# A change to a kernel

A Trainium2 kernel in raw Bass. Each change is traced through the code before it is run; then its result is given, and at the end why.

## The inputs

From the reference program:

~~~python
D_MODEL = 1024
BATCH = 1
SEQ = 256
DEPTH = 1
CHUNK = 64
N_META = 16
META_PAD = CHUNK - N_META
D_MIX = D_MODEL
GLA_HEADS = 4
GLA_VAL = D_MIX // 2
GLA_DV = GLA_VAL // GLA_HEADS
GLA_KEY = GLA_VAL // 2
GLA_DK = GLA_KEY // GLA_HEADS
GLA_GATE_RANK = 16
GLA_TAU = 16.0
SSD_INNER = D_MIX - GLA_VAL
SSD_HEADDIM = 64
SSD_HEADS = SSD_INNER // SSD_HEADDIM
SSD_GROUPS = 2
SSD_HEADS_PER_GROUP = SSD_HEADS // SSD_GROUPS
SSD_STATE = 128
SSD_CONV = 4
SSD_CONV_CH = SSD_INNER + 2 * SSD_GROUPS * SSD_STATE
IN_SPLITS = (GLA_KEY, GLA_KEY, GLA_VAL, GLA_VAL, GLA_GATE_RANK, SSD_INNER, SSD_CONV_CH, SSD_HEADS)
D_IN_PROJ = sum(IN_SPLITS)
N_EXPERTS = 32
TOP_K = 4
D_FF = D_MODEL
SWIGLU_LIMIT = 7.0
SWIGLU_ALPHA = 1.702
MOE_BLOCK = 256
DEEPNORM_ALPHA = (2.0 * DEPTH) ** 0.25
DEEPNORM_BETA = (8.0 * DEPTH) ** -0.25
LN_EPS = 1e-5
RMS_EPS = 1e-6
kernel_name = "hymba_gla_ssd_deepnorm_moe"
~~~

The reference program's inputs, by name, type and shape:

~~~text
x: float32 [1, 256, 1024]
meta_tokens: float32 [16, 1024]
ln_in_g: float32 [1024]
ln_in_b: float32 [1024]
w_in: float32 [1, 1024, 3096]
gla_w_a2: float32 [1, 16, 256]
gla_b_a: float32 [1, 256]
gla_norm_g: float32 [1, 512]
ssd_conv_w: float32 [1, 4, 1024]
ssd_conv_b: float32 [1, 1024]
ssd_dt_bias: float32 [1, 8]
ssd_a_log: float32 [1, 8]
ssd_d: float32 [1, 8]
ssd_norm_g: float32 [1, 512]
w_out: float32 [1, 1024, 1024]
ln1_g: float32 [1, 1024]
ln1_b: float32 [1, 1024]
router_w: float32 [1, 1024, 32]
router_b: float32 [1, 32]
moe_w_gate: float32 [1, 32, 1024, 1024]
moe_w_up: float32 [1, 32, 1024, 1024]
moe_b_gate: float32 [1, 32, 1024]
moe_b_up: float32 [1, 32, 1024]
moe_w_down: float32 [1, 32, 1024, 1024]
moe_b_down: float32 [1, 32, 1024]
ln2_g: float32 [1, 1024]
ln2_b: float32 [1, 1024]
~~~

## The kernel

This version passes the check below. Parts that the changes do not touch are left out, as marked.

~~~python
import concourse.bass as bass
from concourse import mybir
from contextlib import ExitStack
F32 = mybir.dt.float32
BF16 = mybir.dt.bfloat16
I32 = mybir.dt.int32
U32 = mybir.dt.uint32
ALU = mybir.AluOpType
ACT = mybir.ActivationFunctionType
AX_X = mybir.AxisListType.X
P = 128
D = 1024
KT = D // P
SEQ = 256
NT = SEQ // P
META = 16
TOK = META + SEQ
# ... lines 18 to 21 left out
SIN, SHD, SHEADS, SGRP, SST, NCONV = 512, 64, 8, 2, 128, 4
# ... lines 23 to 27 left out
LN_EPS, RMS_EPS = 1e-5, 1e-6
C_Q, C_K, C_V, C_OG, C_A1, C_Z = 0, 256, 512, 1024, 1536, 1552
C_XBC, C_DT = C_Z + SIN, C_Z + SIN + XBC
MH = (slice(0, META), slice(64, 64 + META))
MH1 = 64 + META
SR = 64 + GRANK + SHEADS
# ... lines 34 to 47 left out
U_XBC, U_K, U_V, U_Q, U_Z, U_OG, U_OUT = 0, 4, 5, 7, 8, 10, 12
def build(nc, x, meta, ln_in_g, ln_in_b, w_in, gla_w_a2, gla_b_a, gla_norm_g, ssd_conv_w, ssd_conv_b,
          ssd_dt_bias, ssd_a_log, ssd_d, ssd_norm_g, w_out, ln1_g, ln1_b, router_w, router_b,
          w_gate, w_up, b_gate, b_up, w_down, b_down, ln2_g, ln2_b, out):
    with ExitStack() as ctx:
        def sb(name, shape, dt=F32):
            return ctx.enter_context(nc.sbuf_tensor(name, shape, dt))
        def sem(name):
            return ctx.enter_context(nc.semaphore(name))
        ring = sb("ring", [P, RING, UW])
        arena = sb("arena", [P, 19392 + NT * D + HW])
        bank = [ctx.enter_context(nc.psum_tensor(f"bank{i}", [P, 512], F32)) for i in range(8)]
# ... lines 60 to 72 left out
        xh = cut(0, NT, D)
        metah = cut(2048, D, parts=META)
# ... lines 75 to 77 left out
        hT = cut(3072, KT, TOK)
        mixT = cut(3072, KT, SEQ)
        h1T = cut(3072, KT, SEQ)
# ... lines 81 to 91 left out
        cacc = cut(11648, 2, TOK)
        csig = cut(12192, 2, TOK)
# ... lines 94 to 98 left out
        prow = cut(16576, P, parts=72)
        w_a2e = cut(16704, GKEY, parts=SR)
        w_small = cut(16960, KT, 24)
        Ss = cut(17856, 3, SIN)
        sT = cut(17856, TOK, parts=SR)
        b_dn = arena[96:96 + NE, 13248:13248 + D]
        cg = [cut(at, D) for at in (11648, 10368)]
        rw = cut(12672, KT, NE)
# ... lines 107 to 128 left out
        rwb = cut(19136, KT * NE)
# ... lines 130 to 139 left out
        rank = cut(8160, 3 * NE, parts=1)
        xcount = cut(8256, 1, parts=1, dt=I32)
        xlist2 = cut(8260, 2, MAXX, parts=1, dt=I32)
        xlist = xlist2[:, 0, :]
        flag_e = cut(9344, 3, NE, parts=1)
# ... lines 145 to 151 stand in the diff
            for s in shape:
                n *= s
            v = small[:, o[0]:o[0] + n]
            o[0] += n
            if len(shape) == 2:
                v = v.rearrange("p (a b) -> p a b", a=shape[0])
            return v
# ... lines 159 to 164 stand in the diff
        alog = sm(SHEADS)
        dskip = sm(SHEADS)
        dt_x = sm(3, SHEADS)
        dt_a = sm(3, SHEADS)
        dt_b = sm(3, SHEADS)
        dt_c = sm(3, SHEADS)
        dt_w = sm(3, SHEADS)
        decs = sm(NCH, SHEADS)
        decg = sm(8)
        ssy, sso = sm(4), sm(8)
        rm, rr, rmt = sm(12), sm(12), sm(12)
        rry, rro = rr[:, 0:4], rr[:, 4:12]
        vnew = sm(3)
        gmax = sm(NT)
        gsum = sm(NT)
        eps = sm(1)
        gq = sm(2, 4)
        bq = sm(2, 4)
        ident = sb("ident", [P, P])
        tri = sb("tri", [P, P])
        residual = tri
        ones = sb("ones", [P, P])
# ... lines 187 to 200 stand in the diff
        dsum_ps, dsum_ok, wx_ok, y1_ok = sem("dsum_ps"), sem("dsum_ok"), sem("wx_ok"), sem("y1_ok")
        la_ps, la_sp, la_ok, D_ps, D_ok, kdec = sem("la_ps"), sem("la_sp"), sem("la_ok"), sem("D_ps"), sem("D_ok"), sem("kdec")
        k_ps, v_ps, v_ok, q_ps, q_ok = sem("k_ps"), sem("v_ps"), sem("v_ok"), sem("q_ps"), sem("q_ok")
        us_ps, Ss_ok, ug_ps, Sg_ok, y_ps, o_ps = sem("us_ps"), sem("Ss_ok"), sem("ug_ps"), sem("Sg_ok"), sem("y_ps"), sem("o_ps")
        z_ps, z_sig, z_ok, og_ps, og_sig = sem("z_ps"), sem("z_sig"), sem("z_ok"), sem("og_ps"), sem("og_sig")
        y_mid, ssq, rms_in, rms, mix_y, o_ok, mix_o = sem("y_mid"), sem("ssq"), sem("rms_in"), sem("rms"), sem("mix_y"), sem("o_ok"), sem("mix_o")
        mixT_ps, mixT_act, mixT_dve, wout_ps = sem("mixT_ps"), sem("mixT_act"), sem("mixT_dve"), sem("wout_ps")
        var1, rstd1, rstd_ok, cen, h1p_ok, cg_ok, bdn_ok = (sem("var1"), sem("rstd1"), sem("rstd_ok"), sem("cen"), sem("h1p_ok"), sem("cg_ok"),
                                                            sem("bdn_ok"))
        h1T_ps, h1T_ok, rw_ok, rbb_ps, rbb_ok, logit_ps = sem("h1T_ps"), sem("h1T_ok"), sem("rw_ok"), sem("rbb_ps"), sem("rbb_ok"), sem("logit_ps")
        top_ok, gexp, mask_ok, pos_ps, gate_ok, GT_ps, GT_ok = (sem("top_ok"), sem("gexp"), sem("mask_ok"), sem("pos_ps"), sem("gate_ok"),
                                                                sem("GT_ps"), sem("GT_ok"))
        count_ps, sel0_ok, oh_ok, xT_dve = sem("count_ps"), sem("sel0_ok"), sem("oh_ok"), sem("xT_dve")
        iota_ok, residual_ok, bparts_ok, list_ok = sem("iota_ok"), sem("residual_ok"), sem("bparts_ok"), sem("list_ok")
        sel_ok, selG_ok, gath_ps, xT_ok, selT_ps, selGT_ok = sem("sel_ok"), sem("selG_ok"), sem("gath_ps"), sem("xT_ok"), sem("selT_ps"), sem("selGT_ok")
        g_ps, u_ps, a_ok, sig_ok, u_ok, as_ok, hid_ok = sem("g_ps"), sem("u_ps"), sem("a_ok"), sem("sig_ok"), sem("u_ok"), sem("as_ok"), sem("hid_ok")
        hidT_ps, hidT_ok, d_ps, yd_ok = sem("hidT_ps"), sem("hidT_ok"), sem("d_ps"), sem("yd_ok")
        scat = [sem(f"scat{t}") for t in range(NT)]
        var2, rstd2, fin = sem("var2"), sem("rstd2"), sem("fin")
        def linker(eng, s):
            n = [0]
            def link(ins):
                n[0] += 1
                ins.then_inc(s, 1)
                eng.wait_ge(s, n[0])
# ... lines 226 to 237 left out
        def w_unit(n):
            return ring[:, n // 2, (n % 2) * HW:(n % 2 + 1) * HW].rearrange("p (k n) -> p k n", k=KT)
# ... lines 240 to 243 left out
        def natural(v):
            return v.rearrange("p (q s a k) -> p q a s k", a=2, s=P, k=2)
        def row_group(v, kt):
            return shuffled(v)[:, kt // RPP, kt % RPP // 2, :, kt % 2]
        def ring_at(it, i):
# ... lines 249 to 268 stand in the diff
                    sp.dma_start(w_a2e[0:GRANK, :], gla_w_a2[0]).then_inc(small_in, 16)
                    sp.dma_start(w_a2e[64:64 + GRANK, :], gla_w_a2[0]).then_inc(small_in, 16)
                    sp.dma_start(w_a2e[24:25, :], gla_b_a).then_inc(small_in, 16)
                    sp.dma_start(dtb, ssd_dt_bias.broadcast_to([P, SHEADS])).then_inc(small_in, 16)
                    sp.dma_start(alog, ssd_a_log.broadcast_to([P, SHEADS])).then_inc(small_in, 16)
                    sp.dma_start(dskip, ssd_d.broadcast_to([P, SHEADS])).then_inc(small_in, 16)
            sp.dma_start(lnbc[:, 0, :], ln_in_g.rearrange("(a n) -> a n", a=1).broadcast_to([P, D])).then_inc(lnin_in, 16)
            sp.dma_start(lnbc[:, 1, :], ln_in_b.rearrange("(a n) -> a n", a=1).broadcast_to([P, D])).then_inc(lnin_in, 16)
# ... lines 277 to 283 stand in the diff
                sp.dma_start(unit_dst(spare[h]), half_src(NE - UNROLL, h // 2, h % 2)).then_inc(spare_in, 16)
            load_spare(0)
            def experts(it):
                first = isinstance(it, int) and it == 0
                for i in range(UPE * UNROLL):
# ... lines 289 to 294 left out
                    if first and i == U_OUT // 2:
# ... lines 296 to 338 left out
        def _(pool):
            link = linker(pool, pool_step)
            link(nc.gpsimd.memset(ident[:, :], 0.0))
            nc.gpsimd.affine_select(out=ident[:, :], in_=ident[:, :], compare_op=ALU.not_equal, fill=1.0,
                                    base=0, pattern=[[-1, P]], channel_multiplier=1).then_inc(consts, 1)
            nc.gpsimd.memset(ones[:, :], 1.0).then_inc(consts, 1)
            link(nc.gpsimd.memset(tri[:, :], 1.0 / TAU))
# ... lines 346 to 351 stand in the diff
                    dst, at = cacc[:, c % 2, :], slice(0, TOK)
                else:
                    dst, at = CT[:, c - 6, :], slice(META, TOK)
                nc.gpsimd.tensor_tensor(dst, cacc[:, c % 2, at], csig[:, c % 2, at], ALU.mult).then_inc(silu, 1)
            pool.wait_ge(small_in, 128)
# ... lines 357 to 363 left out
            pool.wait_ge(hT_ps, KT)
            for t in range(NT):
                link(nc.gpsimd.tensor_tensor(xh[:, t, :], xh[:, t, :], lnbc[:, 0, :], ALU.mult))
                ins = nc.gpsimd.tensor_tensor(xh[:, t, :], xh[:, t, :], lnbc[:, 1, :], ALU.add)
# ... lines 368 to 388 left out
            by_row = lambda v: v.unsqueeze(2).broadcast_to([P, KT, NE])
            link(nc.gpsimd.tensor_tensor(rwb[:, :].rearrange("p (k e) -> p k e", k=KT), rw[:, :, :], by_row(pcol[:, 64:72]), ALU.mult))
            nc.gpsimd.tensor_tensor(rw[:, :, :], rw[:, :, :], by_row(pcol[:, 56:64]), ALU.mult)
            for n in (4 * NE, 2 * NE, NE):
                ins = nc.gpsimd.tensor_tensor(rwb[:, 0:n], rwb[:, 0:n], rwb[:, n:2 * n], ALU.add)
                if n > NE:
                    link(ins)
            ins.then_inc(rw_ok, 1)
        @block.scalar
# ... lines 398 to 414 stand in the diff
                b = bank[7] if c % 2 == 0 else bank[3]
                dst, at = (xs, c * P) if c < 4 else (Bt, (c - 4) * P)
                nc.scalar.activation(dst[:, 0:NT, at:at + P], b[:, 0:2 * P].rearrange("p (t n) -> p t n", t=NT), ACT.Copy)
                nc.scalar.activation(dst[0:META, 2, at:at + P], b[0:META, 2 * P:3 * P], ACT.Copy).then_inc(cT_ok, 1)
            for c in range(XC):
# ... lines 420 to 426 left out
            nc.scalar.activation(sT[0:24, :], bank[0][0:24, 0:TOK], ACT.Copy)
            nc.scalar.activation(sT[64:SR, :], bank[0][64:SR, 0:TOK], ACT.Copy).then_inc(sT_ok, 1)
# ... lines 429 to 431 left out
            link(nc.scalar.activation(alog, alog, ACT.Exp))
            link(nc.scalar.activation(flat(dt_a), flat(dt_x), ACT.Abs))
            link(nc.scalar.activation(flat(dt_a), flat(dt_a), ACT.Exp, scale=-1.0))
            nc.scalar.activation(flat(dt_b), flat(dt_a), ACT.Ln, bias=1.0).then_inc(dt_e, 1)
# ... lines 436 to 440 left out
            link(nc.scalar.activation(tmpf, tmpf, ACT.Exp, scale=-1.0))
            for m in MH:
                link(nc.scalar.activation(expD[m, :], expD[m, :], ACT.Exp, scale=-1.0))
            link(nc.scalar.activation(tmpf, tmpf, ACT.Ln, bias=1.0))
            for m in MH:
                ins = nc.scalar.activation(expD[m, :], expD[m, :], ACT.Ln, bias=1.0)
            ins.then_inc(la_sp, 1)
            act.wait_ge(dsum_ps, 1)
            nc.scalar.activation(flat(dt_w[:, 0:NT, :]), bank[6][:, 0:16], ACT.Exp, scale=TAU)
            nc.scalar.activation(dt_w[0:META, 2, :], bank[6][0:META, 16:24], ACT.Exp, scale=TAU)
            nc.scalar.activation(flat(decs), bank[6][:, 32:64], ACT.Exp).then_inc(dsum_ok, 1)
            act.wait_ge(D_ps, 1)
            nc.scalar.activation(tmpf, bank[2][:, :], ACT.Exp)
            for m in MH:
                nc.scalar.activation(expD[m, :], bank[0][m, 0:HK], ACT.Exp)
            nc.scalar.activation(decg, bank[0][:, GKEY:GKEY + 8], ACT.Exp, scale=1.0 / TAU).then_inc(D_ok, 1)
            act.wait_ge(h_ok, NT)
            act.dma_start(lnbc[:, 0, :], ln1_g.broadcast_to([P, D])).then_inc(ln1_in, 16)
            act.dma_start(lnbc[96:96 + NE, 1, :], ln1_b.broadcast_to([NE, D])).then_inc(ln1_in, 16)
            act.dma_start(gq, ln1_g[0].rearrange("(q s k) -> s q k", q=2, k=4)).then_inc(ln1_in, 16)
            act.dma_start(bq, ln1_b[0].rearrange("(q s k) -> s q k", q=2, k=4)).then_inc(ln1_in, 16)
# ... lines 462 to 469 left out
            nc.scalar.activation(qT[:, :, :].rearrange("p a n -> p (a n)"), bank[5][:, :], ACT.Copy, scale=GDK ** -0.5).then_inc(q_ok, 1)
# ... lines 471 to 496 left out
            inv_sqrt(rm, rr, rms_in, 1, rms)
# ... lines 498 to 516 left out
            nc.scalar.preload_act_table_set("natural_log_exp_and_others")
            for t in range(NT):
                act.wait_ge(var1, t + 1)
                link(nc.scalar.activation(rstd[:, t:t + 1], mv[:, t, 1:2], ACT.Ln, bias=eps[:, 0:1]))
                nc.scalar.activation(rstd[:, t:t + 1], rstd[:, t:t + 1], ACT.Exp, scale=-0.5).then_inc(rstd1, 1)
# ... lines 522 to 526 left out
                for q in range(2):
                    ins = nc.scalar.activation(shuffled(h1p[:, t, :])[:, q, :, :, :], natural(xh[:, t, :])[:, q, :, :, :], ACT.Copy,
                                               scale=rstd[:, t:t + 1])
                ins.then_inc(h1p_ok, 1)
            act.wait_ge(top_ok, 1)
            for t in range(NT):
                ins = nc.scalar.activation(exps[:, t, :], logit[:, t, :], ACT.Exp, bias=gmax[:, t:t + 1])
            ins.then_inc(gexp, 1)
            act.wait_ge(ln1_in, 64)
            def xT_evac(g, half, b, dst, done, upto=4):
# ... lines 537 to 539 left out
                for k in range(upto):
                    ins = nc.scalar.activation(dst[:, k, :], b[:, k * P:(k + 1) * P], ACT.Identity, bias=bq[:, half, k:k + 1],
                                               scale=gq[:, half, k:k + 1])
                ins.then_inc(xT_ok, 1)
            def tile(n, par, first, second, ahead, tail):
                act.wait_ge(a_ok, n + 1)
                nc.scalar.activation(s_c, a_c, ACT.Sigmoid, scale=SALPHA).then_inc(sig_ok, 1)
# ... lines 547 to 575 left out
            inv_sqrt(vtmp[:, 0:NT], rstd[:, 0:NT], var2, 1, rstd2)
# ... lines 577 to 579 left out
            act.wait_ge(out_done, 16 * 2 * NT)
        @block.tensor
        def _(pe):
            link = linker(pe, pe_step)
            mm = nc.tensor.matmul
# ... lines 585 to 609 stand in the diff
                if c == 0:
                    pe.wait_ge(pcol_ok, 1)
                if c >= 2:
                    pe.wait_ge(cT_ok, c - 1)
                src = cacc[:, c % 2, :]
                for t in range(NT):
                    tr(b[:, t * P:(t + 1) * P], src[:, META + t * P:META + (t + 1) * P], ident[:, :])
                tr(b[0:META, 2 * P:3 * P], src[:, 0:META], ident[:, :]).then_inc(cT_ps, 1)
            for c in range(XC):
                n = U_XBC + c // 2
                pe.wait_ge(w_landed[n], 16)
# ... lines 621 to 626 stand in the diff
                if c >= 2:
                    c_transposes(c - 2)
            pe.wait_ge(small_in, 128)
            for kt in range(KT):
                r = 64 * (kt % 2)
                ins = mm(bank[0][r:r + 24, 0:TOK], w_small[:, kt, :], hT[:, kt, :], start=kt < 2, stop=kt >= KT - 2)
            ins.then_inc(sT_ps, 1)
            def token_major(outs, n):
                for t in range(NT):
                    for kt in range(KT):
                        ins = mm(outs[t], hT[:, kt, META + t * P:META + (t + 1) * P], wslot(n, kt), start=kt == 0, stop=kt == KT - 1)
                return ins
            def meta_rows(dst, cols, slots):
                for kt in range(KT):
                    for m, (n, a) in zip(MH, slots):
                        ins = mm(dst[m, :], hT[:, kt, 0:META], wslot(n, kt, a, a + cols), start=kt == 0, stop=kt == KT - 1)
                return ins
            pe.wait_ge(w_landed[U_K], 16)
# ... lines 645 to 648 left out
            for dst, a, m in ((bank[1][:, 0:8], META, P), (bank[1][:, 8:16], META + P, P), (bank[1][0:META, 16:24], 0, META)):
                mm(dst, sT[:, a:a + m], ident[0:SR, GRANK:24], start=True, stop=False)
                ins = mm(dst, sT[:, a:a + m], ident[0:SR, 64 + GRANK:SR], start=False, stop=True)
            ins.then_inc(dtT_ps, 1)
            for t in range(NT):
                mm(bank[2][:, t * 256:(t + 1) * 256], sT[:, META + t * P:META + (t + 1) * P], w_a2e[:, :], start=True, stop=True)
            for g, m in enumerate(MH):
                ins = mm(bank[0][m, 0:HK], sT[:, 0:META], w_a2e[:, g * HK:(g + 1) * HK], start=True, stop=True)
            ins.then_inc(la_ps, 1)
            pe.wait_ge(w_landed[U_V], 16)
# ... lines 659 to 662 left out
            for t in range(NT):
                mm(bank[6][:, t * 8:(t + 1) * 8], tri[:, :], dt_c[:, t, :], start=True, stop=True)
            mm(bank[6][0:META, 16:24], tri[0:META, 0:META], dt_c[0:META, 2, :], start=True, stop=True)
            for c in (0, 2, 1, 3):
# ... lines 667 to 669 left out
                ins = mm(bank[6][:, 32 + c * 8:40 + c * 8], ones[r:r + CHUNK, :], dt_c[r:r + CHUNK, c // 2, :], start=True, stop=True)
            ins.then_inc(dsum_ps, 1)
            pe.wait_ge(la_ok, 1)
            for t in range(NT):
                mm(bank[2][:, t * 256:(t + 1) * 256], tri[:, :], la[:, t, :], start=True, stop=True)
            mm(bank[0][MH[0], 0:HK], tri[MH[0], MH[0]], la_m[MH[0], :], start=True, stop=True)
            for c in (0, 2, 1, 3):
                r = CHUNK * (c % 2)
                if c == 1:
                    link(ins)
                    mm(bank[0][MH[1], 0:HK], tri[MH[1], MH[1]], la_m[MH[1], :], start=True, stop=True)
                for i in range(2):
                    ins = mm(bank[0][:, GKEY + i * 4 + c:GKEY + i * 4 + c + 1], la[r:r + CHUNK, c // 2, i * P:(i + 1) * P],
                             ones[r:r + CHUNK, 0:1], start=True, stop=True)
            ins.then_inc(D_ps, 1)
            pe.wait_ge(w_landed[U_V + 1], 16)
            n = U_V + 1
            for dst, at in ((bank[5], META), (bank[7], META + P)):
                for kt in range(KT):
                    ins = mm(dst[:, 256:512], hT[:, kt, at:at + P], wslot(n, kt), start=kt == 0, stop=kt == KT - 1)
# ... lines 690 to 693 left out
            def ssd_update(c):
                b = bank[ssd_banks[c]]
                for g in range(SGRP):
                    if c == 0:
                        k, w = Bt[0:META, 2, g * SST:(g + 1) * SST], xs[0:META, 2, g * 256:(g + 1) * 256]
# ... lines 699 to 701 left out
                    ins = mm(b[:, g * 256:(g + 1) * 256], k, w, start=True, stop=True)
# ... lines 703 to 706 left out
            pe.wait_ge(w_landed[U_Q], 16)
            pe.wait_ge(v_ok, 1)
            for i in range(2):
                for kt in range(KT):
                    ins = mm(bank[5][:, i * SEQ:(i + 1) * SEQ], wslot(U_Q, kt, i * P, (i + 1) * P), hT[:, kt, META:TOK],
                             start=kt == 0, stop=kt == KT - 1)
            ins.then_inc(q_ps, 1)
            pe.wait_ge(v_ok, 3)
            def gla_update(c):
                b, at = (bank[7], 0) if c == 0 else (bank[3] if c % 2 else bank[2], ((c - 1) // 2) * 256)
                for h in range(GH):
# ... lines 718 to 726 left out
                    ins = mm(dst, kk, vv, start=True, stop=True)
# ... lines 728 to 739 left out
            for hf in range(2):
                n = U_Z + hf
                pe.wait_ge(w_landed[n], 16)
                for t in range(NT):
                    for kt in range(KT):
                        ins = mm(bank[(0, 5)[t]][:, hf * 256:(hf + 1) * 256], hT[:, kt, META + t * P:META + (t + 1) * P], wslot(n, kt),
# ... lines 746 to 753 stand in the diff
                b = bank[(4, 1)[(c - 1) // 2]]
                for g in range(SGRP):
                    ins = mm(b[r:r + CHUNK, g * 256:(g + 1) * 256], CT[:, g, (c - 1) * CHUNK:c * CHUNK], Ss[:, c % 3, g * 256:(g + 1) * 256],
                             start=True, stop=True)
                ins.then_inc(y_ps, 1)
            pe.wait_ge(silu, XC)
            pe.wait_ge(Ss_ok, 3)
            def gla_out(hb):
                for c in range(1, NCH + 1):
                    r = CHUNK * ((c - 1) % 2)
                    t = (c - 1) // 2
                    for i in range(2):
                        q = qT[64 * hb:64 * hb + 64, i, (c - 1) * CHUNK:c * CHUNK]
                        ins = mm(bank[3 - hb][r:r + CHUNK, t * 256 + i * GDV:t * 256 + (i + 1) * GDV], q,
# ... lines 768 to 775 left out
            def mix_transposes(b, src, kts):
                for j, kt in enumerate(kts):
                    for t in range(NT):
                        at = (kt % 4) * P
                        ins = tr(b[:, j * SEQ + t * P:j * SEQ + (t + 1) * P], src[:, t, at:at + P], ident[:, :])
                ins.then_inc(mixT_ps, 1)
            for hf in range(2):
                n = U_OG + hf
                pe.wait_ge(w_landed[n], 16)
                for t in range(NT):
                    for kt in range(KT):
                        ins = mm(bank[(6, 7)[t]][:, hf * 256:(hf + 1) * 256], hT[:, kt, META + t * P:META + (t + 1) * P], wslot(n, kt),
# ... lines 788 to 795 stand in the diff
            def out_part(t, kts, nb, first):
                b = bank[((1, 4), (2, 3))[t][nb]]
                for kt in kts:
                    ins = mm(b[:, :], mixT[:, kt, t * P:(t + 1) * P],
                             ring[:, U_OUT // 2 + nb, :].rearrange("p (a k n) -> p a k n", a=2, k=KT)[:, :, kt, :],
# ... lines 801 to 803 left out
            def h1_transposes(t):
                pe.wait_ge(cen, t + 1)
                for half in range(2):
                    b = bank[((0, 5), (6, 7))[t][half]]
                    for j in range(4):
                        kt = half * 4 + j
                        ins = tr(b[:, j * P:(j + 1) * P], xh[:, t, kt * P:(kt + 1) * P], ident[:, :])
                    ins.then_inc(h1T_ps, 1)
            def logits(t, half):
                pe.wait_ge(h1T_ok, 2 * t + half + 1)
                for kt in range(4 * half, 4 * half + 4):
                    ins = mm(bank[(4, 2)[t]][:, 0:NE], h1T[:, kt, t * P:(t + 1) * P], rw[:, kt, :], start=kt == 0, stop=kt == KT - 1)
                if half:
# ... lines 817 to 824 stand in the diff
            pe.wait_ge(mix_o, 2)
            mix_transposes(bank[6], og, (0, 1))
            mix_transposes(bank[7], og, (2, 3))
            for nb in range(2):
                out_part(1, (4, 5, 6, 7), nb, True)
# ... lines 830 to 837 left out
            mm(bank[1][:, 0:NE], ones[:, :], rwb[:, 0:NE], start=True, stop=True).then_inc(rbb_ps, 1)
# ... lines 839 to 847 left out
            mm(bank[5][:, 0:NE], tri_b[:, :], maskb[:, 0, :], start=True, stop=True).then_inc(pos_ps, 1)
            mm(bank[3][:, 0:NE], ones_b[:, :], maskb[:, 0, :], start=True, stop=False)
# ... lines 850 to 853 left out
            mm(bank[3][:, 0:NE], tri_b[:, :], maskb[:, 1, :], start=False, stop=True).then_inc(pos_ps, 1)
            def counts():
                for t in range(NT):
                    ins = mm(bank[5][0:1, 0:NE], ones_b[:, 0:1], maskb[:, t, :], start=t == 0, stop=t == 1)
                ins.then_inc(count_ps, 1)
            def gate_transposes():
                pe.wait_ge(gate_ok, 1)
                for t in range(NT):
                    ins = mm(bank[7][96:96 + NE, t * P:(t + 1) * P], gate[:, t, :], ident[:, :], start=True, stop=True)
                ins.then_inc(GT_ps, 1)
            def bias_sums():
                pe.wait_ge(GT_ok, 1)
                pe.wait_ge(bdn_ok, 1)
                for t in range(NT):
                    for h in range(2):
                        mm(bank[2 * t + h][:, :], GT[:, t * P:(t + 1) * P], b_dn[:, h * 512:(h + 1) * 512], start=False, stop=False,
                           skip_group_check=True)
            def gather_part(t, half, banks):
                for k in range(4):
                    ins = mm(banks[k][:, k * P:(k + 1) * P], row_group(h1p[:, t, :], 4 * half + k), sel[:, t, :],
                             start=t == 0 and (k == 0 or banks[k] is not banks[k - 1]), stop=t == 1, skip_group_check=True)
                return ins
            def gather(g, pair, half, b):
                pe.wait_ge(sel_ok, pair + 1)
                for k in range(4):
                    for t in range(NT):
                        ins = mm(b[:, k * P:(k + 1) * P], row_group(h1p[:, t, :], 4 * half + k), sel[:, t, :], start=t == 0, stop=t == 1)
                ins.then_inc(gath_ps, 1)
            def scatter(n, t, par):
                pe.wait_ge(selGT_ok, n + 1)
                pe.wait_ge(yd_ok, n + 1)
                for h in range(2):
                    ins = mm(bank[2 * t + h][:, :], selGT[par][h * SL:(h + 1) * SL, t * P:(t + 1) * P], y_s[h * SL:(h + 1) * SL, :],
                             start=False, stop=False, skip_group_check=True)
                ins.then_inc(scat[t], 1)
            def tile(n, par, first, unit_at, arrived, pp, gathers, scatters):
                def hidden(m, b, free, done):
# ... lines 891 to 894 left out
                    for h in range(2):
                        mm(b[h * SL:(h + 1) * SL, :], oh[:, par, :], bparts[:, m, h * 512:(h + 1) * 512], start=True, stop=False)
                    for q in range(UPM):
                        arrived(UPM * m + q)
                        for k in range(RPP):
# ... lines 900 to 902 left out
                            for h in range(2):
                                ins = mm(b[h * SL:(h + 1) * SL, :], (xA[pp], xB)[q][:, k, par * SL:(par + 1) * SL],
                                         unit_at(UPM * m + q, k)[:, h * 512:(h + 1) * 512], start=False, stop=kt == KT - 1)
# ... lines 906 to 915 left out
                for t in range(NT):
                    ins = tr(bank[6][:, t * P:(t + 1) * P], selG[:, par, t, :], ident[:, :])
# ... lines 918 to 928 left out
                for c in range(4):
                    ins = tr(bank[4][:, c * P:(c + 1) * P], row_group(u_c, c), ident[:, :])
# ... lines 931 to 935 left out
                for q in range(UPM):
                    arrived(2 * UPM + q)
                    for k in range(RPP):
                        kt = RPP * q + k
                        for h in range(2):
                            ins = mm(bank[6][h * SL:(h + 1) * SL, :], hidT[:, kt % 4, (kt // 4) * SL:(kt // 4 + 1) * SL],
                                     unit_at(2 * UPM + q, k)[:, h * 512:(h + 1) * 512], start=kt == 0, stop=kt == KT - 1)
                    ins.then_inc(d_ps if q == UPM - 1 else unit_used, 1)
            def experts(it):
                for k in range(UNROLL):
# ... lines 946 to 948 left out
                    def arrived(u):
                        at = ring_at(it, UPE * k + u)
                        if at is None:
                            pe.wait_ge(spare_in, 16 * 2 * SPARE)
# ... lines 953 to 995 left out
        def _(dve):
            link = linker(dve, dve_step)
            ts = nc.vector.tensor_scalar
            tt = nc.vector.tensor_tensor
# ... lines 1000 to 1040 stand in the diff
                    dve.wait_ge(cT_ps, c - 1)
                acc, b = cacc[:, c % 2, :], bank[4 + c % 3]
                link(ts(acc, b[:, 0:TOK], pcol[:, 16 + c:17 + c], pcol[:, 48 + c:49 + c], ALU.mult, ALU.add))
                for j in range(1, NCONV):
                    ins = stt(acc, b[:, j:j + TOK], pcol[:, 16 + 8 * j + c:17 + 8 * j + c], acc, ALU.mult, ALU.add)
                    if j < NCONV - 1:
# ... lines 1047 to 1050 left out
            tt(dt_x[:, 0:NT, :], bank[1][:, 0:16].rearrange("p (t n) -> p t n", t=NT),
               dtb.unsqueeze(1).broadcast_to([P, NT, SHEADS]), ALU.add)
            tt(dt_x[0:META, 2, :], bank[1][0:META, 16:24], dtb[0:META, :], ALU.add).then_inc(dtx_ok, 1)
            dve.wait_ge(dt_e, 1)
            link(ts(dt_c, dt_a, 1.0, None, ALU.add))
            link(ts(dt_w, dt_c, -1.0, None, ALU.add))
            link(tt(dt_w, dt_a, dt_w, ALU.subtract))
            link(nc.vector.reciprocal(dt_c, dt_c))
            link(tt(dt_w, dt_w, dt_c, ALU.mult))
            link(tt(dt_b, dt_b, dt_w, ALU.add))
            link(stt(dt_x, dt_x, 0.0, dt_b, ALU.max, ALU.add))
            stt(dt_c, dt_x, -1.0, alog.unsqueeze(1).broadcast_to([P, 3, SHEADS]), ALU.mult, ALU.mult).then_inc(dt_ok, 1)
            dve.wait_ge(la_sp, 1)
            stt(la[:, :, :].rearrange("p t n -> p (t n)"), bank[2][:, :], 0.0, tmp[:, :, :].rearrange("p t n -> p (t n)"), ALU.min, ALU.subtract)
            for m in MH:
                ins = stt(la_m[m, :], bank[0][m, 0:HK], 0.0, expD[m, :], ALU.min, ALU.subtract)
# ... lines 1067 to 1069 left out
            link(tt(dt_w[0:META, 2, :], dt_w[0:META, 2, :], dt_x[0:META, 2, :], ALU.mult))
            dve.wait_ge(y1_ok, 1)
            for t, m in ((0, P), (1, P), (2, META)):
# ... lines 1073 to 1082 left out
            def ssd_scan(c):
                dve.wait_ge(us_ps, c + 1)
                if c == 0:
                    copy(Ss[:, 0, :], bank[1][:, :]).then_inc(Ss_ok, 1)
# ... lines 1087 to 1093 left out
                tt(new, new, bank[ssd_banks[c]][:, :], ALU.add).then_inc(Ss_ok, 1)
# ... lines 1095 to 1097 left out
            copy(Sg[:, 0, :, :].rearrange("p a n -> p (a n)"), bank[7][:, 0:2 * GDV]).then_inc(Sg_ok, 1)
            for c in range(1, NCH + 1):
# ... lines 1100 to 1102 left out
                for i in range(2):
                    ins = stt(Sg[:, c, i, :], Sg[:, c - 1, i, :], decg[:, i * 4 + c - 1:i * 4 + c], b[:, at + i * GDV:at + (i + 1) * GDV],
                              ALU.mult, ALU.add)
# ... lines 1106 to 1111 left out
            for t in range(NT):
                dve.wait_ge(y_ps, 2 * t + 2)
                link(tt(y1[:, t, :], y1[:, t, :], bank[(4, 1)[t]][:, :], ALU.add))
# ... lines 1115 to 1117 left out
            link(ts(rm[:, 0:4], ssy, 1.0 / 256, RMS_EPS, ALU.mult, ALU.add))
            ts(rm[:, 4:12], sso, 1.0 / GDV, RMS_EPS, ALU.mult, ALU.add).then_inc(rms_in, 1)
            dve.wait_ge(rms, 1)
            dve.wait_ge(rms_in, 1)
            refine(rr, rm, rmt)
            dve.wait_ge(normg_in, 32)
            for t in range(NT):
                for g in range(SGRP):
                    at = slice(g * 256, (g + 1) * 256)
                    ins = stt(z_t[:, t, at], y1[:, t, at], rry[:, 2 * t + g:2 * t + g + 1], normg[:, GVAL + g * 256:GVAL + (g + 1) * 256],
                              ALU.mult, ALU.mult)
                ins.then_inc(mix_y, 1)
            for t in range(NT):
                for h in range(GH):
                    ins = stt(o_n[:, t, h * GDV:(h + 1) * GDV], bank[3 - h % 2][:, t * 256 + (h // 2) * GDV:t * 256 + (h // 2 + 1) * GDV],
# ... lines 1133 to 1140 left out
            copy(mixT[:, 2:4, :].rearrange("p a n -> p (a n)"), bank[7][:, :]).then_inc(mixT_dve, 1)
            dve.wait_ge(bias_in, 96)
            link(copy(bparts[:, :, :], braw[:, :, :]))
            for n in (2 * NE, NE):
                link(tt(braw[0:n, :, :], braw[0:n, :, :], bparts[0:n, :, :], ALU.subtract))
                ins = copy(bparts[0:n, :, :], braw[0:n, :, :])
# ... lines 1147 to 1151 left out
            stt(b_dn, lnbc[96:96 + NE, 1, :], DN_ALPHA, b_dn, ALU.mult, ALU.add).then_inc(bdn_ok, 1)
            dve.wait_ge(h_ok, NT)
            def add_mix(t, nb):
                dve.wait_ge(wout_ps, 2 * t + nb + 1)
                at = slice(nb * 512, (nb + 1) * 512)
                link(stt(xh[:, t, at], xh[:, t, at], DN_ALPHA, bank[((1, 4), (2, 3))[t][nb]][:, :], ALU.mult, ALU.add))
                return nc.vector.bn_stats(stats[:, nb, :], xh[:, t, at])
            def centre(t):
                nc.vector.bn_aggr(mv[:, t, :], stats[:, :, :]).then_inc(var1, 1)
                dve.wait_ge(var1, t + 1)
                ts(xh[:, t, :], xh[:, t, :], mv[:, t, 0:1], None, ALU.subtract).then_inc(cen, 1)
                link(ts(vtmp[:, t:t + 1], mv[:, t, 1:2], LN_EPS, None, ALU.add))
# ... lines 1164 to 1170 left out
            def scaled(t):
                dve.wait_ge(cen, t + 1)
                stt(cg[t][:, :], xh[:, t, :], rstd[:, t:t + 1], lnbc[:, 0, :], ALU.mult, ALU.mult).then_inc(cg_ok, 1)
# ... lines 1174 to 1194 left out
            tt(rbb[:, :], bank[1][:, 0:NE], rb, ALU.add).then_inc(rbb_ok, 1)
# ... lines 1196 to 1201 left out
            ts(gmax, top8[:, :, 0], -1.0, None, ALU.mult).then_inc(top_ok, 1)
            place(1).then_inc(sel_ok, 1)
            ts(oh[:, 0, :], ones[0:96, 0:SL], eid[0:96, 0:1], None, ALU.mult).then_inc(oh_ok, 1)
# ... lines 1205 to 1230 left out
            def weigh(done, e, par, j=0):
# ... lines 1232 to 1234 left out
                if not isinstance(e, int) or e:
                    ts(oh[:, par, :], ones[0:96, 0:SL], eid[0:96, column(e)], None, ALU.mult).then_inc(oh_ok, 1)
# ... lines 1237 to 1246 left out
            copy(xcount, rank[:, 3 * NE - 1:3 * NE]).then_inc(list_ok, 1)
            def tile(n, par, first, after, pair):
# ... lines 1249 to 1253 left out
                ts(shuffled(a_c)[:, 0, :, :, :], natural(bank[4][:, :])[:, 0, :, :, :], LIMIT, None, ALU.min).then_inc(a_ok, 1)
# ... lines 1255 to 1257 left out
                ts(shuffled(u_c)[:, 0, :, :, :], natural(bank[5][:, :])[:, 0, :, :, :], LIMIT, -LIMIT, ALU.min, ALU.max).then_inc(u_ok, 1)
# ... lines 1259 to 1262 left out
                stt(u_c, u_c, 1.0, a_c, ALU.add, ALU.mult).then_inc(hid_ok, 1)
# ... lines 1264 to 1266 left out
                copy(y_s, bank[6][:, :]).then_inc(yd_ok, 1)
# ... lines 1268 to 1276 left out
            with dve.If(nx > 0):
# ... lines 1278 to 1290 left out
                copy(xlist2[:, :, :], xlf[:, :, :]).then_inc(list_ok, 1)
# ... lines 1292 to 1305 left out
            ts(vtmp[:, 0:NT], mv[:, 0:NT, 1], LN_EPS, None, ALU.add).then_inc(var2, 1)
# ... lines 1307 to 1314 left out
            for t in range(NT):
                for h in range(2):
                    at = slice(h * 512, (h + 1) * 512)
                    stt(z2[:, t, at], z2[:, t, at], rstd[:, t:t + 1], lnbc[:, 1, at], ALU.mult, ALU.add).then_inc(fin, 1)
# ... lines 1319 to 1334 left out
~~~

## The check

Each version is built for the chip and then run in the instruction-level simulator with its race detector on. The run must end, and the outputs must be finite and agree with the reference within bounds. A version can fail by a data race, a semaphore race, a deadlock, NaN or inf, wrong values, a read of memory that it has not written, or a refusal by the build. The simulator fills memory that was never written with NaN and refuses most reads of bytes that still belong to an earlier tile. The race detector takes semaphore waits and drains, with what follows from them, as order. Queue order serves between TensorE's matmuls and transposes, except in the row-tile case below; on another engine it does not order a compute instruction's write after an earlier compute instruction's read, whatever the distance. It also counts as data races, when nothing orders them, two engines on one PSUM bank and 32-partition quadrant, reads included; two matmuls from different row tiles of one tiling mode into one bank and quadrant; and two Pool instructions in which different Q7 cores both read or both write the same 16 partitions, the cores being counted from each operand's start partition. A wait on an engine's compute instruction covers its earlier compute instructions. Most reads of SBUF or PSUM bytes last written under another tensor's name are refused, padding included.

## Change 1, to the kernel above

~~~diff
--- before.py
+++ after.py
@@ -145,7 +145,7 @@
         flag_j = cut(9440, 3, NE, parts=1)
         xlf = cut(9536, 2, MAXX, parts=1)
         xscr = cut(9568, 3 * NE, parts=1)
-        small = sb("small", [P, 352])
+        small = sb("small", [P, 356])
         o = [0]
         def sm(*shape):
             n = 1
@@ -159,6 +159,7 @@
         stats = sm(2, 6)
         mv = sm(3, 2)
         rstd = sm(3)
+        nmr = sm(3)
         vtmp = sm(3)
         pcol = sm(72)
         dtb = sm(SHEADS)
@@ -187,14 +188,14 @@
         x_in = [sem(f"x_in{t}") for t in range(NT)]
         meta_in, params_in, small_in, lnin_in, normg_in = sem("meta_in"), sem("params_in"), sem("small_in"), sem("lnin_in"), sem("normg_in")
         ln1_in, ln2_in, bias_in, late_in, out_done = sem("ln1_in"), sem("ln2_in"), sem("bias_in"), sem("late_in"), sem("out_done")
-        w_landed = [sem(f"w_landed{n}") for n in range(16)]
+        w_landed = [sem(f"w_landed{n}") for n in range(12)]
         landed = [sem(f"landed{s}") for s in range(RING)]
-        spare_in = sem("spare_in")
+        spare_in, wout_in = sem("spare_in"), sem("wout_in")
         unit_used = sem("unit_used")
-        half_used = sem("half_used")
         consts, zeroed, pads = sem("consts"), sem("zeroed"), sem("pads")
         pe_step, dve_step, act_step, pool_step, xstep = sem("pe_step"), sem("dve_step"), sem("act_step"), sem("pool_step"), sem("xstep")
-        var_in, rstd_in, xhat = sem("var_in"), sem("rstd_in"), sem("xhat")
+        var_in, rstd_in, nmr_m, nmr_0 = sem("var_in"), sem("rstd_in"), sem("nmr_m"), sem("nmr_0")
+        hat_m, hat_0, hat_1 = sem("hat_m"), sem("hat_0"), sem("hat_1")
         pcol_ps, pcol_ok, hT_ps, hT_act, hT_dve, h_ok = sem("pcol_ps"), sem("pcol_ok"), sem("hT_ps"), sem("hT_act"), sem("hT_dve"), sem("h_ok")
         conv_ps, conv, csig_ok, silu, cT_ps, cT_ok = sem("conv_ps"), sem("conv"), sem("csig_ok"), sem("silu"), sem("cT_ps"), sem("cT_ok")
         sT_ps, sT_ok, dtT_ps, dtx_ok, dt_e, dt_ok = sem("sT_ps"), sem("sT_ok"), sem("dtT_ps"), sem("dtx_ok"), sem("dt_e"), sem("dt_ok")
@@ -249,20 +250,16 @@
             if isinstance(it, int) and it == ROUNDS - 1:
                 return None if i < SPARE else i - SPARE
             return i
+        def hT_bank(kt):
+            return bank[(4, 5, 6, 7, 0, 1, 2, 3)[kt]][:, 3:3 + TOK]
         block = ctx.enter_context(nc.Block())
         @block.sync
         def _(sp):
             for t in range(NT):
                 sp.dma_start(xh[:, t, :], x[0, t * P:(t + 1) * P, :]).then_inc(x_in[t], 16)
-            sp.dma_start(prow[0:8, :], ln_in_g.rearrange("(c p) -> c p", p=P)).then_inc(params_in, 16)
-            sp.dma_start(prow[8:16, :], ln_in_b.rearrange("(c p) -> c p", p=P)).then_inc(params_in, 16)
-            sp.dma_start(prow[16:48, :], ssd_conv_w[0].rearrange("j (c p) -> (j c) p", p=P)).then_inc(params_in, 16)
-            sp.dma_start(prow[48:56, :], ssd_conv_b[0].rearrange("(c p) -> c p", p=P)).then_inc(params_in, 16)
-            sp.dma_start(prow[56:64, :], ln1_g[0].rearrange("(c p) -> c p", p=P)).then_inc(params_in, 16)
-            sp.dma_start(prow[64:72, :], ln1_b[0].rearrange("(c p) -> c p", p=P)).then_inc(params_in, 16)
             for n, c0 in enumerate(W_ORDER):
                 sp.dma_start(w_unit(n), w_in[0, :, c0:c0 + 256].rearrange("(k p) n -> p k n", p=P)).then_inc(w_landed[n], 16)
-                if n == 3:
+                if n == 7:
                     sp.dma_start(w_small[:, :, 0:GRANK], w_in[0, :, C_A1:C_A1 + GRANK].rearrange("(k p) n -> p k n", p=P)).then_inc(small_in, 16)
                     sp.dma_start(w_small[:, :, GRANK:24], w_in[0, :, C_DT:C_DT + SHEADS].rearrange("(k p) n -> p k n", p=P)).then_inc(small_in, 16)
                     sp.wait_ge(zeroed, 1)
@@ -277,7 +274,7 @@
             sp.dma_start(normg[:, 0:GVAL], gla_norm_g.broadcast_to([P, GVAL])).then_inc(normg_in, 16)
             sp.dma_start(normg[:, GVAL:D], ssd_norm_g.broadcast_to([P, SIN])).then_inc(normg_in, 16)
             for n in range(4):
-                sp.dma_start(w_unit(U_OUT + n), w_out[0, :, 256 * n:256 * n + 256].rearrange("(k p) n -> p k n", p=P)).then_inc(w_landed[U_OUT + n], 16)
+                sp.dma_start(w_unit(U_OUT + n), w_out[0, :, 256 * n:256 * n + 256].rearrange("(k p) n -> p k n", p=P)).then_inc(wout_in, 16)
             w_used = [((conv_ps, 4),), ((conv_ps, 8),), ((k_ps, 1), (v_ps, 3)), ((q_ps, 1),), ((z_ps, 2),), ((og_ps, 2),),
                       ((wout_ps, 3),), ((wout_ps, 4),)]
             def load_spare(h):
@@ -346,6 +343,15 @@
             link(nc.gpsimd.affine_select(out=tri[:, :], in_=tri[:, :], compare_op=ALU.is_gt, fill=0.0,
                                          base=0, pattern=[[-1, P]], channel_multiplier=1))
             nc.gpsimd.memset(tri[CHUNK:P, 0:CHUNK], 0.0).then_inc(consts, 1)
+            pool.wait_ge(rstd_in, 1)
+            y, v, w = rstd[0:META, 2:3], vtmp[0:META, 2:3], vnew[0:META, 2:3]
+            link(nc.gpsimd.tensor_scalar(v, mv[0:META, 2, 1:2], LN_EPS, None, ALU.add))
+            link(nc.gpsimd.tensor_tensor(w, y, y, ALU.mult))
+            link(nc.gpsimd.tensor_tensor(w, w, v, ALU.mult))
+            link(nc.gpsimd.tensor_scalar(w, w, -0.5, 1.5, ALU.mult, ALU.add))
+            link(nc.gpsimd.tensor_tensor(y, y, w, ALU.mult))
+            link(nc.gpsimd.tensor_tensor(w, mv[0:META, 2, 0:1], y, ALU.mult))
+            nc.gpsimd.tensor_scalar(nmr[0:META, 2:3], w, -1.0, None, ALU.mult).then_inc(nmr_m, 1)
             for c in range(XC):
                 pool.wait_ge(csig_ok, c + 1)
                 if c < 6:
@@ -398,17 +404,34 @@
         def _(act):
             link = linker(act, act_step)
             act.dma_start(metah[:, :], meta).then_inc(meta_in, 16)
+            act.dma_start(prow[0:8, :], ln_in_g.rearrange("(c p) -> c p", p=P)).then_inc(params_in, 16)
+            act.dma_start(prow[8:16, :], ln_in_b.rearrange("(c p) -> c p", p=P)).then_inc(params_in, 16)
+            act.dma_start(prow[16:48, :], ssd_conv_w[0].rearrange("j (c p) -> (j c) p", p=P)).then_inc(params_in, 16)
+            act.dma_start(prow[48:56, :], ssd_conv_b[0].rearrange("(c p) -> c p", p=P)).then_inc(params_in, 16)
+            act.dma_start(prow[56:64, :], ln1_g[0].rearrange("(c p) -> c p", p=P)).then_inc(params_in, 16)
+            act.dma_start(prow[64:72, :], ln1_b[0].rearrange("(c p) -> c p", p=P)).then_inc(params_in, 16)
+            nc.scalar.preload_act_table_set("natural_log_exp_and_others")
             def inv_sqrt(src, dst, wait_for, n, done):
                 act.wait_ge(wait_for, n)
                 link(nc.scalar.activation(dst, src, ACT.Ln))
                 nc.scalar.activation(dst, dst, ACT.Exp, scale=-0.5).then_inc(done, 1)
             def mixT_evac(b, kt):
                 nc.scalar.activation(mixT[:, kt:kt + 2, :].rearrange("p a n -> p (a n)"), b[:, :], ACT.Copy).then_inc(mixT_act, 1)
-            inv_sqrt(vtmp, rstd, var_in, 1, rstd_in)
+            def inv_std(t, n, m):
+                act.wait_ge(var_in, n)
+                link(nc.scalar.activation(rstd[0:m, t:t + 1], mv[0:m, t, 1:2], ACT.Ln, bias=eps[0:m, 0:1]))
+                nc.scalar.activation(rstd[0:m, t:t + 1], rstd[0:m, t:t + 1], ACT.Exp, scale=-0.5).then_inc(rstd_in, 1)
+            inv_std(2, 1, META)
+            act.wait_ge(nmr_m, 1)
+            nc.scalar.activation(metah[:, :], metah[:, :], ACT.Identity, bias=nmr[0:META, 2:3], scale=rstd[0:META, 2:3]).then_inc(hat_m, 1)
+            inv_std(0, 2, P)
+            inv_std(1, 3, P)
+            act.wait_ge(nmr_0, 1)
+            nc.scalar.activation(xh[:, 0, :], xh[:, 0, :], ACT.Identity, bias=nmr[:, 0:1], scale=rstd[:, 0:1]).then_inc(hat_0, 1)
             act.wait_ge(pcol_ok, 1)
             for kt in range(0, KT, 2):
                 act.wait_ge(hT_ps, kt + 1)
-                nc.scalar.activation(hT[:, kt, :], bank[kt % 4][:, 0:TOK], ACT.Identity, bias=pcol[:, 8 + kt:9 + kt],
+                nc.scalar.activation(hT[:, kt, :], hT_bank(kt), ACT.Identity, bias=pcol[:, 8 + kt:9 + kt],
                                      scale=pcol[:, kt:kt + 1]).then_inc(hT_act, 1)
             def c_evac(c):
                 act.wait_ge(cT_ps, c + 1)
@@ -585,25 +608,26 @@
             tr = nc.tensor.transpose
             def keep_clock(b, n):
                 for _ in range(n):
-                    tr(b[:, 0:P], ident[:, :], ident[:, :])
+                    mm(b[:, 0:P], ident[:, :], ident[:, :], start=True, stop=True)
             def wslot(n, kt, a=0, b=256):
                 return w_unit(n)[:, kt, a:b]
             pe.wait_ge(consts, 3)
+            keep_clock(bank[0], 26)
             pe.wait_ge(params_in, 96)
-            tr(bank[7][:, 0:72], prow[:, :], ident[0:72, 0:72]).then_inc(pcol_ps, 1)
-            keep_clock(bank[0], 40)
-            pe.wait_ge(xhat, 3)
+            tr(bank[3][:, 0:72], prow[:, :], ident[0:72, 0:72]).then_inc(pcol_ps, 1)
+            keep_clock(bank[0], 4)
+            pe.wait_ge(pads, 1)
+            pe.wait_ge(hat_m, 1)
             for kt in range(KT):
-                if kt >= 4:
-                    pe.wait_ge(hT_act if kt % 2 == 0 else hT_dve, kt // 2 - 1)
-                b = bank[kt % 4]
-                tr(b[:, 0:META], metah[:, kt * P:(kt + 1) * P], ident[0:META, 0:META])
-                for t in range(NT):
-                    ins = tr(b[:, META + t * P:META + (t + 1) * P], xh[:, t, kt * P:(kt + 1) * P], ident[:, :])
-                ins.then_inc(hT_ps, 1)
-            pe.wait_ge(hT_act, KT // 2)
-            pe.wait_ge(hT_dve, KT // 2)
-            pe.wait_ge(pads, 1)
+                if kt == 7:
+                    pe.wait_ge(pcol_ok, 1)
+                tr(hT_bank(kt)[:, 0:META], metah[:, kt * P:(kt + 1) * P], ident[0:META, 0:META])
+            pe.wait_ge(hat_0, 1)
+            for kt in range(KT):
+                tr(hT_bank(kt)[:, META:META + P], xh[:, 0, kt * P:(kt + 1) * P], ident[:, :])
+            pe.wait_ge(hat_1, 1)
+            for kt in range(KT):
+                tr(hT_bank(kt)[:, META + P:TOK], xh[:, 1, kt * P:(kt + 1) * P], ident[:, :]).then_inc(hT_ps, 1)
             def c_transposes(c):
                 b = bank[7] if c % 2 == 0 else bank[3]
                 pe.wait_ge(silu, c + 1)
@@ -621,6 +645,8 @@
                 if c >= 3:
                     pe.wait_ge(conv, c - 2)
                 for kt in range(KT):
+                    if c == 0:
+                        pe.wait_ge(hT_act if kt % 2 == 0 else hT_dve, kt // 2 + 1)
                     ins = mm(bank[4 + c % 3][:, 3:3 + TOK], wslot(n, kt, (c % 2) * P, (c % 2) * P + P), hT[:, kt, :],
                              start=kt == 0, stop=kt == KT - 1)
                 ins.then_inc(conv_ps, 1)
@@ -746,8 +772,6 @@
                                  start=kt == 0, stop=kt == KT - 1)
                     if hf:
                         ins.then_inc(z_ps, 1)
-                if not hf:
-                    ins.then_inc(half_used, 1)
             def ssd_out(c):
                 pe.wait_ge(Ss_ok, c + 1)
                 r = CHUNK * ((c - 1) % 2)
@@ -788,8 +812,6 @@
                                  start=kt == 0, stop=kt == KT - 1)
                     if hf:
                         ins.then_inc(og_ps, 1)
-                if not hf:
-                    ins.then_inc(half_used, 1)
             pe.wait_ge(mix_y, 2)
             mix_transposes(bank[0], z_t, (4, 5))
             mix_transposes(bank[5], z_t, (6, 7))
@@ -817,8 +839,7 @@
                     ins.then_inc(logit_ps, 1)
             def residual_part(t, h):
                 mm(bank[2 * t + h][:, :], residual[:, :], cg[t][:, h * 512:(h + 1) * 512], start=True, stop=False, skip_group_check=True)
-            for n in range(4):
-                pe.wait_ge(w_landed[U_OUT + n], 16)
+            pe.wait_ge(wout_in, 64)
             pe.wait_ge(mixT_act, 2)
             for nb in range(2):
                 out_part(0, (4, 5, 6, 7), nb, True)
@@ -1000,41 +1021,45 @@
             stt = nc.vector.scalar_tensor_tensor
             copy = nc.vector.tensor_copy
             for b in (4, 5, 6):
-                nc.vector.memset(bank[b][:, 0:NCONV - 1], 0.0).then_inc(pads, 1)
-            link(nc.vector.memset(sT[:, :], 1.0))
+                link(nc.vector.memset(bank[b][:, 0:NCONV - 1], 0.0))
+            nc.vector.memset(sT[:, :], 1.0).then_inc(pads, 1)
             link(nc.vector.memset(mv[:, :, :], 1.0))
             link(nc.vector.memset(dt_x[:, :, :], 0.0))
-            nc.vector.memset(eps, LN_EPS)
+            link(nc.vector.memset(eps, LN_EPS))
             nc.vector.memset(w_a2e[:, :], 0.0).then_inc(zeroed, 1)
+            dve.wait_ge(zeroed, 1)
             def refine(y, v, t):
                 link(tt(t, y, y, ALU.mult))
                 link(tt(t, t, v, ALU.mult))
                 link(ts(t, t, -0.5, 1.5, ALU.mult, ALU.add))
                 link(tt(y, y, t, ALU.mult))
+            counted = [0]
             def moments(src, n, t):
                 for i in range(2):
                     last = nc.vector.bn_stats(stats[0:n, i, :], src[:, i * 512:(i + 1) * 512])
                 link(last)
-                link(nc.vector.bn_aggr(mv[0:n, t, :], stats[0:n, :, :]))
+                counted[0] += 1
+                nc.vector.bn_aggr(mv[0:n, t, :], stats[0:n, :, :]).then_inc(var_in, 1)
+                dve.wait_ge(var_in, counted[0])
+            dve.wait_ge(meta_in, 16)
+            moments(metah[:, :], META, 2)
             for t in range(NT):
                 dve.wait_ge(x_in[t], 16)
                 moments(xh[:, t, :], P, t)
-            dve.wait_ge(meta_in, 16)
-            moments(metah[:, :], META, 2)
-            ts(vtmp, mv[:, :, 1], LN_EPS, None, ALU.add).then_inc(var_in, 1)
             dve.wait_ge(pcol_ps, 1)
-            copy(pcol, bank[7][:, 0:72]).then_inc(pcol_ok, 1)
-            dve.wait_ge(rstd_in, 1)
-            dve.wait_ge(var_in, 1)
-            refine(rstd, vtmp, vnew)
-            for t in range(NT):
-                ts(xh[:, t, :], xh[:, t, :], mv[:, t, 0:1], rstd[:, t:t + 1], ALU.subtract, ALU.mult).then_inc(xhat, 1)
-            ts(metah[:, :], metah[:, :], mv[0:META, 2, 0:1], rstd[0:META, 2:3], ALU.subtract, ALU.mult).then_inc(xhat, 1)
+            copy(pcol, bank[3][:, 0:72]).then_inc(pcol_ok, 1)
+            for t in range(NT):
+                link(ts(vtmp[:, t:t + 1], mv[:, t, 1:2], LN_EPS, None, ALU.add))
+                dve.wait_ge(rstd_in, t + 2)
+                refine(rstd[:, t:t + 1], vtmp[:, t:t + 1], vnew[:, t:t + 1])
+                if t == 0:
+                    stt(nmr[:, 0:1], mv[:, 0, 0:1], -1.0, rstd[:, 0:1], ALU.mult, ALU.mult).then_inc(nmr_0, 1)
+            ts(xh[:, 1, :], xh[:, 1, :], mv[:, 1, 0:1], rstd[:, 1:2], ALU.subtract, ALU.mult).then_inc(hat_1, 1)
             dve.wait_ge(pcol_ok, 1)
             for kt in range(1, KT, 2):
                 dve.wait_ge(hT_ps, kt + 1)
-                ts(hT[:, kt, :], bank[kt % 4][:, 0:TOK], pcol[:, kt:kt + 1], pcol[:, 8 + kt:9 + kt], ALU.mult, ALU.add).then_inc(hT_dve, 1)
-            dve.wait_ge(pads, 3)
+                ts(hT[:, kt, :], hT_bank(kt), pcol[:, kt:kt + 1], pcol[:, 8 + kt:9 + kt], ALU.mult, ALU.add).then_inc(hT_dve, 1)
+            dve.wait_ge(pads, 1)
             for c in range(XC):
                 dve.wait_ge(conv_ps, c + 1)
                 if c >= 2:
~~~

### Trace

1. Hunks in order.
 - `small` grows from 352 to 356 columns, and `nmr = sm(3)` is new.
 - Semaphores: `w_landed` goes from 16 to 12. `half_used` and `xhat` go. `wout_in, nmr_m, nmr_0, hat_m, hat_0, hat_1` come.
 - `hT_bank(kt)` maps kt 0..7 to banks 4,5,6,7,0,1,2,3, columns 3..274.
 - SP: six `prow` loads leave, the small loads move from n==3 to n==7, and W_out signals `wout_in`.
 - Pool: refinement and `nmr` for the meta rows.
 - ACT: `prow` loads, table preload, `inv_std`, normalisation of `metah` and `xh[:,0]`, hT evacuation through `hT_bank`.
 - PE: `keep_clock` by matmul, `prow` transpose to bank 3, three transpose passes, hT waits inside conv c=0, no `half_used`, one `wout_in` wait.
 - DVE: linked memsets, one `pads` increment, per-tile moments, refinement of two tiles, `hat_1`.

2. Space. `nmr` takes 3 columns and `small` gains 4, so an allocation within 352 stays within 355. SBUF growth is 16 bytes per partition. HW is KT*256 = 2048 by `w_unit`. With UW = 2*HW and eight slots (inferred from eight `w_used` entries) `ring` takes 131072 bytes. `arena` takes (19392+2048+2048)*4 = 93952, `small` 1424, and `ident`, `tri`, `ones` 1536. The sum is 227984 of 229376, which leaves 1392. The Trainium skill's SBUF page gives 224 KiB active and about 208 usable after descriptor scratch; the old kernel was already above the second figure under this inference, so the build evidently does not reserve all of that scratch here. Lines 60 to 72 may hold more buffers. Overflow would need the old slack to be under 16 bytes, which the printed lines do not suggest.

3. Semaphore count: -4 (`w_landed`), -1 (`half_used`), -1 (`xhat`), +6 new. The net is 0. Printed `w_used` never names `half_used`. The printed `w_landed` reads use U_XBC..U_OG+1 = 0..11. Further uses could only be in left-out lines.

4. DVE start. The bank 4, 5, 6 memsets are linked, and the `sT` memset increments `pads` to 1. A wait for 1 covers all four. `eps` is linked, `w_a2e` increments `zeroed`, and DVE waits for it. SP's `zeroed` wait at n==7 depends only on these memsets, so no cycle arises. The small loads still number 2+3+3 = 8, which gives 128. Region 16960..17151 of `w_small` overlaps neither `prow` (16576..16703) nor `w_a2e` (16704..16959).

5. Moments. Meta comes first: DVE waits `meta_in` 16, `link(last)` covers both bn_stats, bn_aggr increments `var_in` to 1 and DVE waits 1. Tile 0 gives 2, tile 1 gives 3. Does tile 0's bn_stats overwrite `stats` before the meta bn_aggr has read it? The wait on `counted[0]` closes that. `mv` is memset and linked before.

6. ACT `inv_std(2, 1, META)`: it waits `var_in` 1 and reads `mv[0:16,2,1:2]` and `eps`, both completed before that increment. Ln is linked, and Exp raises `rstd_in` to 1. Pool waits `rstd_in` 1, which inherits `var_in` 1. Pool writes vtmp, vnew and rstd column 2, each result linked before the next read:
 - w = y*y, then w*v, then -0.5w+1.5, then y = y*w.
 - w = mean*y, then nmr = -w.

 The formula is the same as `refine`. All operands are SBUF at partition 0, so Q7 core 0 alone is used. DVE uses columns 0 and 1 only, so no bytes meet.

7. ACT then waits `nmr_m` 1 and runs Identity(scale*x + bias) on `metah`. That gives x*r - mean*r, the wanted value. DVE's bn_stats read of `metah` finished before `var_in` 1, and the DMA is covered through the same chain. `hat_m` follows. Pool's wait needs only ACT's first Exp, so there is no cycle.

8. Tiles 0 and 1. `inv_std(0,2,P)` raises `rstd_in` to 2, and `inv_std(1,3,P)` to 3. DVE t=0 waits 2, refines column 0, whose last write is linked, then the stt gives mean*(-1)*rstd and `nmr_0` = 1. DVE t=1 waits 3. Could `rstd_in` 2 be met by another increment? Only ACT increments it, in order. ACT waits `nmr_0` before reading refined `rstd[:,0:1]`, and its own Exp write to that column came before DVE's write, ordered by `rstd_in` 2. DVE normalises `xh[:,1,:]` and signals `hat_1`. Its bn_stats reads were closed by `var_in` 3.

9. A cycle around `pcol`? DVE waits `pcol_ps` after moments. PE posts it after `consts` 3 and `params_in` 96. Pool's third `consts` increment precedes its `rstd_in` wait. The six `prow` loads are issued by ACT before any wait. PE's `pcol_ok` wait at kt=7 follows `hat_m`, which needs no `pcol`. The order is acyclic.

10. PE bank use. `keep_clock` writes bank 0 columns 0..127 with start and stop set, before any data is kept there. The `prow` transpose writes bank 3 columns 0..71. DVE copies it out, and `hT_bank(7)` is bank 3, first written after `pcol_ok`. The `keep_clock` call after it touches only bank 0. PE writes banks 4, 5, 6 after `pads` 1. All transposes start at column 3, so zero pads in 0..2 survive. `first_mm` clears bits and not data, as the Trainium skill's PSUM page says, so the three passes into one bank keep each other's columns.

11. Widths: 3..18 meta, 19..146 tile 0, 147..274 tile 1. 275 columns fit within 512. The meta transposes use 16 rows at partition 0 and the others 128 rows at partition 0. Neither is a second row tile of one mode.

12. Evacuation. The last pass increments `hT_ps` once per kt, so kt+1 means bank kt is complete. First trip: ACT waits 1 and reads bank 4 while PE writes 5 onward. Middle: DVE kt=3 waits 4 and reads bank 7. Last: kt=7 waits 8 and reads bank 3. ACT and DVE banks are disjoint by parity. `pcol_ok` is waited on both sides.

13. Conv c=0 writes bank 4. At kt=0 PE waits `hT_act` 1, so bank 4 is evacuated before the overwrite. kt=1 waits `hT_dve` 1, kt=6 waits `hT_act` 4, kt=7 waits `hT_dve` 4. c=1 and c=2 into banks 5 and 6, and later `c_transposes` into 7 and 3, therefore follow every evacuation. DVE reads banks 4..6 at columns j..j+271, at most 274, with its own pads completed.

14. Pool's later in-place scaling of `xh` waits `hT_ps` 8. That covers all transposes of `xh`, and through `hat_0` and `hat_1` also the ACT and DVE writers. No bytes are left unordered by the removal of `xhat`.

15. W_out: four DMAs share `wout_in`, and PE waits 64, the full sum, so no partial count serves. The removed `half_used` increments took no printed wait with them. The preloaded set contains Ln and Exp, and the cheap Identity is in every set by the Trainium skill's ScalarE page.

16. Later uses: DVE and ACT reuse vtmp and rstd columns 0 and 1 after `var1`, long after step 8 by chained waits. Partitions 16..127 of column 2 are never written now, and no printed line reads them.

17. Weighing: no fault is found. The riskiest access is conv c=0 rewriting bank 4 just after it held hT, closed by `pe.wait_ge(hT_act if kt % 2 == 0 else hT_dve, kt // 2 + 1)`. Remaining risk lies in the left-out lines and the tight SBUF sum. The forecast is a pass.

Verdict before the run: it passes the check (chance of passing: 86 in 100).

### Result

The version passed the check.

## Why change 1 passed

A near version failed with a semaphore race:

~~~text
SemaphoreRace: PE (I-989) waits for semaphore $112 w_landed0 >= 16, which can be met by SP (I-54) (incremented it to 16) and also by SP (I-79) (incremented it to 32): on hardware the wait may pass after either.
~~~

From that version to this one:

~~~diff
--- before.py
+++ after.py
@@ -191,5 +191,5 @@
         w_landed = [sem(f"w_landed{n}") for n in range(12)]
         landed = [sem(f"landed{s}") for s in range(RING)]
-        spare_in = sem("spare_in")
+        spare_in, wout_in = sem("spare_in"), sem("wout_in")
         unit_used = sem("unit_used")
         consts, zeroed, pads = sem("consts"), sem("zeroed"), sem("pads")
@@ -275,5 +275,5 @@
             sp.dma_start(normg[:, GVAL:D], ssd_norm_g.broadcast_to([P, SIN])).then_inc(normg_in, 16)
             for n in range(4):
-                sp.dma_start(w_unit(U_OUT + n), w_out[0, :, 256 * n:256 * n + 256].rearrange("(k p) n -> p k n", p=P)).then_inc(w_landed[n], 16)
+                sp.dma_start(w_unit(U_OUT + n), w_out[0, :, 256 * n:256 * n + 256].rearrange("(k p) n -> p k n", p=P)).then_inc(wout_in, 16)
             w_used = [((conv_ps, 4),), ((conv_ps, 8),), ((k_ps, 1), (v_ps, 3)), ((q_ps, 1),), ((z_ps, 2),), ((og_ps, 2),),
                       ((wout_ps, 3),), ((wout_ps, 4),)]
@@ -623,5 +623,4 @@
                     pe.wait_ge(pcol_ok, 1)
                 tr(hT_bank(kt)[:, 0:META], metah[:, kt * P:(kt + 1) * P], ident[0:META, 0:META])
-            keep_clock(bank[1], 0)
             pe.wait_ge(hat_0, 1)
             for kt in range(KT):
@@ -841,6 +840,5 @@
             def residual_part(t, h):
                 mm(bank[2 * t + h][:, :], residual[:, :], cg[t][:, h * 512:(h + 1) * 512], start=True, stop=False, skip_group_check=True)
-            for n in range(4):
-                pe.wait_ge(w_landed[n], 32)
+            pe.wait_ge(wout_in, 64)
             pe.wait_ge(mixT_act, 2)
             for nb in range(2):
~~~

The change cuts `w_landed` from 16 semaphores to 12, so the four W_out loads that used `w_landed[U_OUT + n]`, indices 12 to 15, need another counter. The line that keeps this right is `.then_inc(wout_in, 16)` on those loads, matched by one `pe.wait_ge(wout_in, 64)`. Four loads of 16 make 64, the full sum, so no partial count can satisfy the wait.

The near version used `.then_inc(w_landed[n], 16)` for n 0 to 3, with later waits for 32. Its message names `w_landed0`: PE (I-989) waits for 16, which SP (I-54) can meet and SP (I-79) also raises to 32. I-54 is likely the first w_in unit's load and I-79 the first W_out load. SP's printed lines put no wait on PE's use of that unit between them.

The deciding rule comes from the message: a wait must not be satisfiable by an increment that it does not count and that is ordered neither after the wait nor after the increments that it counts. The Trainium skill's DMA page gives the hardware reason: engines finish independently, so a later DMA's increments can fill the count before an earlier one has fully landed.

The original kernel was protected by separate semaphores for units 12 to 15. The near version's `keep_clock(bank[1], 0)` loops zero times and is inert.

The trace in hindsight. The forecast was right. Step 15 decided the case: it found `wout_in` shared by four DMAs but awaited only at their full sum, 4 × 16 = 64. It did not consider sharing a semaphore with the w_in loads, which is what the near version got wrong. Steps 9 to 13, on the `pcol` order, the banks and the conv c=0 waits, also hold.



Step 2 rested on an inferred slot count and on left-out allocations; steps 3, 15 and 16 rested partly on unprinted uses. The pass settles, for the build and the simulator, that the allocation fits and that no left-out line needs `half_used`, `xhat` or `w_landed` beyond index 11.

To carry over. When a change shrinks a list of DMA semaphores, check that each displaced load gets a counter which no earlier threshold wait reads, unless the load's increment is ordered after that wait or after the increments that it counts, and that loads sharing one with no such order between them are awaited only at their full sum.
